# A change to a kernel

A Trainium2 kernel in raw Bass. Each change is traced through the code before it is run; then its result is given, and at the end why.

## The inputs

From the reference program:

~~~python
D_MODEL = 1024
BATCH = 1
SEQ = 256
DEPTH = 1
CHUNK = 64
MIX_WIDTH = D_MODEL
CONV_WIDTH = MIX_WIDTH // 2
CONV_KSIZE = 31
RW_WIDTH = MIX_WIDTH - CONV_WIDTH
RW_HEAD_DIM = 64
RW_HEADS = RW_WIDTH // RW_HEAD_DIM
LORA_W = 64
LORA_A = 64
LORA_G = 128
RW_PROJ = 3 * RW_WIDTH + LORA_W + LORA_A + LORA_G
IN_PROJ = 2 * CONV_WIDTH + RW_PROJ
PEER_HEADS = 8
PEER_NKEYS = 128
PEER_TOPK = 16
PEER_QDIM = 256
PEER_N_EXPERTS = PEER_NKEYS * PEER_NKEYS
PEER_TOKEN_BLOCK = 128
ALPHA = (2.0 * DEPTH) ** 0.25
BETA = (8.0 * DEPTH) ** -0.25
LN_EPS = 1e-5
GN_EPS = 64e-5
MEM_LEN = 256
HEAD_DIM = 64
EPS = 1e-6
CONV_CH = D_MODEL // 4
MOBA_WIDTH = D_MODEL // 2
N_MOBA_HEADS = MOBA_WIDTH // HEAD_DIM
GLA_WIDTH = D_MODEL // 4
N_GLA_HEADS = 4
GLA_DV = GLA_WIDTH // N_GLA_HEADS
GLA_DK = GLA_DV // 2
GLA_KEY_WIDTH = N_GLA_HEADS * GLA_DK
GLA_GATE_RANK = 16
GLA_GATE_NORMALIZER = 16.0
GLA_CHUNK = 64
MOBA_BLOCK = 256
MOBA_TOPK = 3
MOBA_QCHUNK = 32
CONV_K = 3
N_XATTN_HEADS = 4
def setup_inputs(seed=0):
    out = dict(first_inputs(seed))
    for name, value in second_inputs(seed + 1).items():
        if name != "x":
            out[name + "_2"] = value
    return out
def setup_inputs(seed=0):
    import zlib
    import numpy as np
    out = dict(_drawn_inputs(seed))
    spreads = {}
    factors = {'cond_b': 3.762,
     'conv_b': 6.8,
     'conv_ln_g': 8.0,
     'conv_ln_b': 8.0,
     'rw_w2': 8.0,
     'rw_a0': 8.0,
     'rw_kk': 8.0,
     'rw_ka': 7.241,
     'rw_rk': 3.635,
     'rw_lnx_g': 8.0,
     'rw_lnx_b': 8.0,
     'sc_conv_b_2': 6.086,
     'gla_b_gate_2': 8.0,
     'gla_norm_g_2': 3.992,
     'norm_xattn_g_2': 8.0,
     'norm_mem_g_2': 7.272,
     'ffn_conv_b_2': 23.459,
     'norm_ffn_g_2': 8.0}
    for name, (base, spread) in spreads.items():
        noise = np.random.default_rng([zlib.crc32(name.encode()), seed]).standard_normal(out[name].shape)
        drawn = base * np.exp(spread * noise) if base else spread * noise
        out[name] = __import__('jax').numpy.asarray(drawn.astype(out[name].dtype))
    for name, factor in factors.items():
        out[name] = (out[name] * factor).astype(out[name].dtype)
    return out
~~~

## The kernel

This version passes the check below. Parts that the changes do not touch are left out, as marked.

~~~python
from contextlib import ExitStack
import math
import concourse.bass as bass
from concourse import mybir
F32 = mybir.dt.float32
U32 = mybir.dt.uint32
F32R = mybir.dt.float32r
ALU = mybir.AluOpType
ACT = mybir.ActivationFunctionType
AX = mybir.AxisListType.X
P = 128
SEQ = 256
D = 1024
NT = SEQ // P
KD = D // P
CHUNK = 64
# ... lines 17 to 21 left out
NHEAD = 8
HD = 64
NKEYS = 128
PEER_H = 8
TOPK = 16
# ... lines 27 to 29 left out
LOWEST = -3.0e38
FF = 2752
FF_PAIRS = -(-FF // P)
PROJ = ("gqk", "v1", "q0", "ch", "q1", "k0", "k1", "v0", "gv", "go", "cc", "cb")
SLOTS = 4
SLOT = 4096
# ... lines 36 to 42 stand in the diff
MOD_BESIDE = {2: 4, 4: 5, 8: 6, 16: 7}
LEVELS = (2, 4, 8, 16, 32)
TAPS_BESIDE = {2: 2, 4: 3, 8: 3}
PAIR_HEADS = ((0, 2), (1, 3), (4, 6), (5, 7))
# ... lines 47 to 49 left out
FIRST_SCORES = (("query", 0), ("scores", 0), ("query", 1), ("query", 2), ("scores", 1), ("query", 3), ("scores", 2), ("scores", 3))
def second_row(n, r, j):
    return r == 1 and (j, n) != (0, PEER_H)
def v_buffer(n, r, j):
    return second_row(n, r, j), j, second_row(n, r, j) and j == 0 and n > PEER_H
# ... lines 55 to 59 left out
QUERY_OF_HALF = ((4, 0), (4, 1), (5, 0), (5, 1), None, (6, 0), (6, 1), (7, 0), (7, 1), None)
QUERIES_BESIDE = [[("query", *q)] if q else [] for q in QUERY_OF_HALF]
for _s, _q in enumerate(QUERY_OF_HALF):
# ... lines 63 to 68 stand in the diff
    return [(("mod", b), "dve" if b < 4 else "act")]
JOBS = [(("c_T",), "act")]
for _b in (2, 0):
# ... lines 72 to 143 left out
    bank_of, before = {}, {}
    job_in, kept, turn = [None] * BANKS, set(), 0
    for job, _ in JOBS:
# ... lines 147 to 186 left out
    RAW_AT.append((COLS, sum(n for _, n in _tile)))
# ... lines 188 to 211 left out
def block_kernel(nc, A, out):
    ctx = ExitStack()
    with ctx:
        sems, counts = {}, {}
        def sem(name):
            if name not in sems:
                sems[name] = ctx.enter_context(nc.semaphore(name))
            return sems[name]
        def sb(name, shape, dt=F32):
            return ctx.enter_context(nc.sbuf_tensor(name, shape, dt))
        PS = ctx.enter_context(nc.psum_tensor("banks", [P, BANKS, 512], F32))
        mm_done = sem("mm_done")
        emptied = {"act": sem("emptied_by_act"), "dve": sem("emptied_by_dve"), "dots": sem("u_free"), "conv": sem("conv_ready")}
# ... lines 225 to 237 left out
        def computed(eng, *name):
            eng.wait_ge(mm_done, number[name] + 1)
        def was_emptied(eng, *name):
            by, n = turn[name]
            eng.wait_ge(emptied[by], n)
# ... lines 243 to 250 left out
        ident = sb("ident", [P, P])
        zeros = sb("zeros", [P, P])
        ones = sb("ones", [P, P])
        mean_all = sb("mean_all", [P, P])
# ... lines 255 to 258 left out
        spread = sb("spread", [P, P])
        level, earlier_c, ident_c = masks[:, 0:6, :], masks[:, 6:8, :], masks[:, 8, :]
        alibi = sb("alibi", [P, 3 * P])
        iota = sb("iota", [P, TOPK])
# ... lines 263 to 268 left out
        st = sb("st", [P, 64])
# ... lines 270 to 274 left out
        arena = sb("arena", [P, ARENA])
# ... lines 276 to 329 left out
        keysT = ring[:, 2, 0:2 * PEER_H * P].rearrange("p (a b) -> p a b", b=P)
        q_of = ring[:, 2, 2 * PEER_H * P:2 * PEER_H * P + 4 * SEQ].rearrange("p (a b c) -> p a b c", a=2, b=2)
        memx = ring[:, 2, 0:NT * D].rearrange("p (a b) -> p a b", b=D)
        memT = ring[:, 2, NT * D:].rearrange("p (a b) -> p a b", b=SEQ)
        s12 = at(0, NT * PEER_H + 1, 2 * NKEYS)
        u_rows, v_rows = at(4352, 8, D), at(12544, 8, D)
        diag = at(20736, 2, 8, P)
        def v_row(n, r, j):
            if not second_row(n, r, j):
                return v_rows[:, j, :]
            if j == 0:
                return mem_kv[:, :] if n < PEER_H else ring[:, 1, D:2 * D]
            return ring[:, 0, (j - 1) * D:j * D] if j < 4 else ring[:, 3, (j - 4) * D:(j - 3) * D]
# ... lines 343 to 348 stand in the diff
        cand = at(TK + 256, TOPK, TOPK)
        hit = at(TK + 512, 2, TOPK, TOPK)
        SM = 22784
        best = at(SM, 2, TOPK)
        best_i = at(SM + 32, 2 * TOPK).bitcast(U32).rearrange("p (a b) -> p a b", b=TOPK)
        best_f = at(SM + 64, 2, TOPK)
        sc = at(SM + 96, TOPK)
        sc_i = at(SM + 112, TOPK).bitcast(U32)
        half_i = at(SM + 128, 2 * TOPK).bitcast(U32).rearrange("p (a b) -> p a b", b=TOPK)
        half_f = at(SM + 160, 2, TOPK)
        picked = at(SM + 192, 2, TOPK)
        gate_e = at(SM + 224, TOPK)
# ... lines 361 to 364 left out
        stage = at(SM + 864, 2 * TOPK).bitcast(U32).rearrange("p (a b) -> p a b", b=TOPK)
        experts = at(SM + 304, (NT * PEER_H + 1) * TOPK).bitcast(U32)
        gates = at(SM + 592, (NT * PEER_H + 1) * TOPK)
# ... lines 368 to 385 left out
        hi_proj = parts("hi_proj", arena_at + 4 * 19808, 3, KD, 2 * P)
        hi_lr = parts("hi_lr", arena_at + 4 * 28000, KD, 16)
        xn2 = at(5632, NT, D)
# ... lines 389 to 397 left out
        top, total = at(28128, NHEAD, NT), at(28144, NHEAD, NT)
# ... lines 399 to 455 left out
        for name, s, _ in BLOCKS:
# ... lines 457 to 459 left out
        def slot(*name):
            return ring[:, place[name][0], :]
        def low(*name):
            return low_slot[place[name][0]][:, :]
        def proj_columns(memory, name):
            block, c = {"cb": (0, 0), "cc": (0, 256), "ch": (1, 0), "q0": (1, 256), "q1": (2, 0), "k0": (2, 256), "k1": (3, 0),
                        "v0": (3, 256), "v1": (4, 0), "gqk": (4, 256), "gv": (5, 0), "go": (5, 256)}[name]
            return memory("w_in_2", block)[:, 0:KD * 512].rearrange("p (k n) -> p k n", n=512)[:, :, c:c + 256], block
        def in_columns(memory, kind, i):
            block = i // 2 + (0 if kind == "in_conv" else 2)
            n, c = (256, 0) if (kind, i) == ("in_rw", 6) else (512, i % 2 * 256)
            return memory("w_in", block)[:, 0:KD * n].rearrange("p (k n) -> p k n", n=n)[:, :, c:c + 256], block
        def loaded(eng, *name):
            s, n, _ = place[name]
            eng.wait_ge(slot_in[s], n)
        def own_steps(eng, own):
            last = [own, 0]
            def signal(ins, s, n=1):
                counts[id(s)] = counts.get(id(s), 0) + n
                ins.then_inc(s, n)
                last[:] = [s, counts[id(s)]]
# ... lines 481 to 486 left out
        block = ctx.enter_context(nc.Block())
        @block.sync
        def _(sp):
# ... lines 490 to 492 left out
            for name, s, free_after in BLOCKS:
# ... lines 494 to 501 left out
                if name == ("w_lr",):
                    sp.wait_ge(v_in(LAST, 1, 7), 16 * v_landings(LAST, 1, 7))
                for dst, src in loads:
                    sp.dma_start(dst, src).then_inc(slot_in[s], 16)
# ... lines 506 to 510 left out
        def _(pool):
# ... lines 512 to 542 left out
            for i in range(2):
                step(g.affine_select(out=earlier[:, i, :], in_=same_head[:, :], pattern=[[1, P]], compare_op=ALU.is_ge,
                                     fill=0.0, base=i - 1, channel_multiplier=-1))
# ... lines 546 to 578 left out
            def add_taps(n):
                for k in range(tap["k"], tap["k"] + n):
                    pool.wait_ge(sem("tap_ready"), k)
                    signal(g.tensor_tensor(conv[:, 2:4, :], conv[:, 2:4, :], taps(k), ALU.add), sem("taps_added"))
# ... lines 583 to 596 left out
            def copy_rows(n):
                pool.wait_ge(sem("experts_ready"), n + 1)
                g.tensor_copy(stage[:, n % 2, :], experts[:, n * TOPK:(n + 1) * TOPK]).then_inc(sem("staged"), 1)
            def gather(n):
                pool.wait_ge(sem("staged"), n + 1)
                for r in range(2):
# ... lines 603 to 609 left out
                    for j in range(8):
                        if last_use(n, r, j):
                            pool.wait_ge(sem("v_free"), last_use(n, r, j))
# ... lines 613 to 628 left out
        def _(pe):
            state_of = {"n": 0}
            def early(*name):
                for job in JOB_BEFORE[name]:
                    was_emptied(pe, *job)
                return bank(*name)
# ... lines 635 to 641 left out
            def done(ins):
                ins.then_inc(mm_done, 1)
# ... lines 644 to 657 left out
            def transposes(b, tiles):
                for i, v in enumerate(tiles):
                    last = nc.tensor.transpose(b[0:v.shape[1], i * P:i * P + v.shape[0]], v, ident[0:v.shape[0], 0:v.shape[0]])
                return last
# ... lines 662 to 743 left out
            def copies_T(name):
                if name == "v":
                    src = lambda j, t: v_[:, j, t * P:(t + 1) * P]
                    was_emptied(pe, "in_rw", 5)
                elif name == "kkd":
                    pe.wait_ge(sem("kr_ready"), 1)
                    src = lambda j, t: kr[:, j, t, 0, :]
                else:
                    pe.wait_ge(sem(name + "_ready"), 1)
                    src = lambda j, t, a=(kend if name == "kend" else bend): a[:, j, t * P:(t + 1) * P]
# ... lines 754 to 923 left out
            def next_state(c):
# ... lines 925 to 930 left out
                src = psi[:, 0, :, :] if c == 1 else state[:, 0, :, :]
# ... lines 932 to 948 left out
            for t in range(NT):
# ... lines 950 to 953 left out
                for c in range(max(2 * t, 1), 2 * t + 2):
                    src = psi[:, 0, :, :] if c == 1 else state[:, c - 2, :, :]
                    half = CHUNK * (c % 2)
# ... lines 957 to 1002 left out
            def scores(h, t):
                b = begin("scores", h, t)
                was_emptied(pe, "query", h, t)
                for half in range(2):
                    last = mm(b[:, half * NKEYS:(half + 1) * NKEYS], q_of[:, h % 2, half, t * P:(t + 1) * P], keysT[:, half * PEER_H + h, :],
                              start=True, stop=True)
                done(last)
            def place_h2(t):
                for i, job in enumerate(JOB_BEFORE["h2_P", t]):
                    was_emptied(pe, *job)
                    last = mm(h2_banks[t][:, i * 512:i * 512 + 512], ident[:, :], h2[:, t, i * 512:i * 512 + 512], start=True, stop=True)
                last.then_inc(sem("h2_placed"), 1)
            for t in range(NT):
# ... lines 1016 to 1020 left out
                for what, h in FIRST_SCORES:
                    if (what, h, t) == ("query", 1, 0):
                        place_h2(0)
                    query(h, t) if what == "query" else scores(h, t)
            fill = masks[:, 0:8, :].rearrange("p a b -> p (a b)")
# ... lines 1026 to 1039 stand in the diff
                for what, h, t in QUERIES_BESIDE[2 * n + r]:
                    query(h, t) if what == "query" else scores(h, t)
            def memory(r):
                w = weights(512, "wkv")
                if r == 0:
# ... lines 1045 to 1050 left out
                    loaded(pe, "wkv")
# ... lines 1052 to 1057 left out
            for t in range(NT):
                acc = [early("y2", t, i) for i in range(2)]
                for i in range(2):
                    mm(acc[i], zeros[:, :], fill, start=True, stop=False)
                if t == 0:
                    for n in range(HEADS_BESIDE):
                        sum_v(n, acc, lambda r, n=n: queries_beside(n, r))
                    place_h2(1)
                else:
                    sum_v(t * PEER_H, acc, memory)
                acc = [begin("y2", t, i) for i in range(2)]
                head = t * PEER_H + 1 if t else HEADS_BESIDE
                with pe.Fori(head, LAST if t else PEER_H) as n:
# ... lines 1071 to 1085 stand in the diff
                p = PROJ.index(name)
                pe.wait_ge(sem("proj_split"), p + 2)
                hi, lo = hi_proj[:, p % 3, :, :], proj_columns(low, name)[0]
                for e in range(2):
                    for k in range(KD):
                        if name in ("v0", "v1", "gv"):
                            tok = slice(e * P, (e + 1) * P)
                            s, m = (hi_h[:, k, tok], lo_h[:, k, tok]), (hi[:, k, :], lo[:, k, :])
                        else:
                            f = slice(e * P, (e + 1) * P)
# ... lines 1096 to 1098 left out
            b = begin("proj", "lr")
            pe.wait_ge(sem("proj_split"), 1)
            lo = low("w_lr")[:, 0:KD * 16].rearrange("p (k n) -> p k n", n=16)
# ... lines 1102 to 1252 left out
            acc = {(t, i): begin("down", t, i) for t in range(NT) for i in range(2)}
            def down(kt, t, i):
                n = min(P, FF - kt * P)
                w = low("down", kt // 4)[0:n, (kt % 4) * D:(kt % 4 + 1) * D]
                tok, half = slice(t * P, (t + 1) * P), slice(i * 512, i * 512 + 512)
# ... lines 1258 to 1273 left out
        def _(act):
# ... lines 1275 to 1297 left out
            for e, tile in enumerate(RAW_TILES):
                at_ = 0
                for name, n in tile:
# ... lines 1301 to 1303 left out
                    elif name in ("ffn_a", "ffn_g"):
                        f0, full = (0 if name == "ffn_a" else FF), FF // P
                        for q in range(4):
                            src = A["ffn_conv_b_2"][0] if q == 0 else A["ffn_conv_w_2"][0, q - 1]
# ... lines 1308 to 1311 left out
                    else:
                        flat = A[name]
                        while len(flat.shape) > 1:
                            flat = flat.rearrange("a b -> (a b)") if len(flat.shape) == 2 else flat.rearrange("a b c -> (a b) c")
# ... lines 1316 to 1323 left out
            for e in range(5):
                if e >= 3:
                    act.wait_ge(sem("raw_zero"), 2)
                for dst, src in loads[e]:
                    act.dma_start(dst, src).then_inc(params_in, 16)
# ... lines 1329 to 1333 left out
            for i in range(2):
                for t in range(NT):
                    k, tok = slice(4 * i, 4 * i + 4), slice(t * P, (t + 1) * P)
                    was_emptied(act, "x_T", t, i)
                    signal(fn(hi_h1[:, k, tok], hT[:, k, tok], ACT.Copy), sem("h1_high"))
            def in_high(p):
                w, block = in_columns(slot, *SPLIT_IN[p])
# ... lines 1341 to 1343 left out
                signal(fn(hi_in[p % 3][:, :, :], w, ACT.Copy), sem("in_high"))
# ... lines 1345 to 1490 left out
            def query(h, t):
# ... lines 1492 to 1495 left out
                empty(fn(q_of[:, h % 2, :, t * P:(t + 1) * P], b, ACT.Copy), "query", h, t)
            def scores(h, t):
                computed(act, "scores", h, t)
                empty(fn(s12[:, h + PEER_H * t, :], bank("scores", h, t)[:, 0:2 * NKEYS], ACT.Copy), "scores", h, t)
            def soft(heads):
                act.wait_ge(sem("best_ready"), heads)
                fn(gate_e, sc, ACT.Exp, bias=st[:, 50:51], accum_out=st[:, 51:52]).then_inc(sem("soft_ready"), 1)
            def gate_diagonals(n, r):
                act.wait_ge(sem("gates_ready"), n + 1)
                act.nop(nofuse=True)
                act.drain()
                for j in range(8):
                    fn(gate_diag[:, j, :], ident[:, :], ACT.Copy, scale=gates[:, bass.ds(n * TOPK + (8 * r + j), 1)])
            def activate(n, between=None):
                for r in range(2):
                    act.wait_ge(sem("u_free"), n * 16 + 8 * (r + 1))
                    fn(gz[:, r, :], z[:, r, :], ACT.Gelu).then_inc(sem("gelu_ready"), 1)
# ... lines 1513 to 1522 stand in the diff
                            soft(n + 2)
                    elif r == 0:
                        gate_diagonals(n, 1)
                    if between:
                        between(r)
            def queries_beside(n, r):
                for what, h, t in QUERIES_BESIDE[2 * n + r]:
                    query(h, t) if what == "query" else scores(h, t)
            input_T(0)
            std(1, 0)
            for what, h in FIRST_SCORES:
                query(h, 0) if what == "query" else scores(h, 0)
                if (what, h) == ("query", 1):
                    soft(1)
                elif (what, h) == ("scores", 1):
                    std(1, 0)
            input_T(1)
            for what, h in FIRST_SCORES:
                query(h, 1) if what == "query" else scores(h, 1)
# ... lines 1542 to 1562 left out
            for t in range(NT):
                if t:
                    for tm in range(NT):
                        std(tm, 2, 1.0 / D)
                    activate(t * PEER_H, memory)
                with act.Fori(HEADS_BESIDE if t == 0 else t * PEER_H + 1, PEER_H if t == 0 else LAST) as n:
                    activate(n)
# ... lines 1570 to 1592 stand in the diff
                    dst, scale = {"q0": (q2[:, 0:2, :], HD ** -0.5), "q1": (q2[:, 2:4, :], HD ** -0.5), "k0": (k2[:, 0:2, :], 1.0),
                                  "k1": (k2[:, 2:4, :], 1.0), "v0": (v2[:, :, 0:256], 1.0), "v1": (v2[:, :, 256:512], 1.0),
                                  "gqk": (gqk, 1.0), "gv": (gv, 1.0), "cb": (cb, 1.0), "ch": (ch2, 1.0)}[name]
                    computed(act, "proj", name)
                    empty(fn(dst, bank("proj", name).rearrange("p (a b) -> p a b", a=2), ACT.Copy, scale=scale), "proj", name)
            computed(act, "proj", "lr")
            empty(fn(glr[0:16, :], bank("proj", "lr")[0:16, 0:SEQ], ACT.Copy), "proj", "lr")
            project("gqk")
            proj_high(3)
# ... lines 1602 to 1609 left out
            proj_high(4)
# ... lines 1611 to 1629 left out
            def out2_high(i):
# ... lines 1631 to 1633 left out
                signal(fn(hi_out[i][:, :, :], w, ACT.Copy), sem("out2_high"))
            def mixed_high(n):
                act.wait_ge(sem("mix2_ready"), n)
                k = (slice(6, 8), slice(0, 2))[n - 1]
                signal(fn(hi_y2[:, k, :], y2T[:, k, :], ACT.Copy), sem("y2_high"))
# ... lines 1639 to 1648 left out
            for j in range(NPAIR):
                computed(act, "att_o", j)
                signal(fn(hi_y2[:, 2 + j, :], bank("att_o", j)[:, 0:SEQ], ACT.Copy), sem("att_o_high"))
# ... lines 1652 to 1655 left out
            def up_high(i):
# ... lines 1657 to 1661 left out
                signal(fn(hi_w[:, i % 4, :, 0:n], w, ACT.Copy), sem("up_high"))
# ... lines 1663 to 1713 left out
            def ff_high(i):
                n = min(P, FF - i * P)
                act.wait_ge(sem("ff_ready"), i + 1)
                signal(fn(hi_ff[0:n, i, :], ffT[0:n, i, :], ACT.Copy), sem("ff_high"))
# ... lines 1718 to 1743 left out
        def _(dve):
# ... lines 1745 to 1765 left out
            def mean_and_variance(t):
                signal(v.bn_aggr(st[:, 2 * t:2 * t + 2], st[:, 8 + 12 * t:20 + 12 * t]), sem("var_ready"))
            def centred(dst, src, t):
                return v.tensor_scalar(dst, src, st[:, 2 * t:2 * t + 1], st[:, 6 + t:7 + t], ALU.subtract, ALU.mult)
            def mean_square(junk, src, t):
                signal(v.scalar_tensor_tensor(out=junk, in0=src, scalar=1.0, in1=src, op0=ALU.mult, op1=ALU.mult,
                                              accum_out=st[:, 2 * t + 1:2 * t + 2]), sem("var_ready"))
# ... lines 1773 to 1789 left out
            for i in range(2):
                half = slice(i * 512, i * 512 + 512)
# ... lines 1792 to 1804 left out
            for n, (i, t) in enumerate((i, t) for i in range(2) for t in range(NT)):
                k, tok = slice(4 * i, 4 * i + 4), slice(t * P, (t + 1) * P)
                dve.wait_ge(sem("h1_high"), n + 1)
                signal(v.tensor_tensor(lo_h1[:, k, tok], hT[:, k, tok], hi_h1[:, k, tok], ALU.subtract), sem("h1_split"))
            def in_low(p):
                (w, _), (dst, _) = in_columns(slot, *SPLIT_IN[p]), in_columns(low, *SPLIT_IN[p])
                dve.wait_ge(sem("in_high"), p + 1)
                signal(v.tensor_tensor(dst, w, hi_in[p % 3][:, :, :], ALU.subtract), sem("in_split"))
# ... lines 1813 to 1859 left out
            signal(v.tensor_tensor(sig_w, cum, sig_w, ALU.subtract), sem("cum_ready"))
# ... lines 1861 to 1902 left out
            for t in range(NT):
# ... lines 1904 to 1916 left out
                signal(v.tensor_tensor(invT[:, t, :, :], invT[:, t, :, :], heads(ident_c), ALU.add), sem("inv_start"))
# ... lines 1918 to 1975 left out
            signal(v.tensor_tensor(conv, conv, conv_r.unsqueeze(1).to_broadcast([P, 4, SEQ]), ALU.mult), sem("conv_n_ready"))
# ... lines 1977 to 1991 left out
            def norm(dst, src, t, gain, shift_, stats=True):
# ... lines 1993 to 1999 left out
                return v.scalar_tensor_tensor(out=dst, in0=dst, scalar=st[:, 6 + t:7 + t], in1=shift_, op0=ALU.mult, op1=ALU.add)
            def add_gated(name, gate, t, alpha=ALPHA):
                for i in range(2):
                    half = slice(i * 512, i * 512 + 512)
                    computed(dve, name, t, i)
                    empty(v.tensor_tensor(h2[:, t, half], bank(name, t, i), gate[:, half], ALU.mult), name, t, i)
                    settled()
                    step(v.scalar_tensor_tensor(out=x[:, t, half], in0=x[:, t, half], scalar=alpha, in1=h2[:, t, half], op0=ALU.mult,
                                                op1=ALU.add))
# ... lines 2009 to 2013 left out
            for t in range(NT):
                add_gated("out1", gate1, t)
                step(norm(x[:, t, :], x[:, t, :], t, ln1_g, ln1_b, stats=False))
# ... lines 2017 to 2124 stand in the diff
            settled()
            for j in range(V_ON_DVE):
                dve.wait_ge(v_in(LAST, 1, j), 16 * v_landings(LAST, 1, j))
                if j == 0:
                    step(v.tensor_scalar(y_dve, v_row(LAST, 1, j), aw[:, j:j + 1], None, ALU.mult))
                else:
                    step(v.scalar_tensor_tensor(out=y_dve, in0=v_row(LAST, 1, j), scalar=aw[:, j:j + 1], in1=y_dve, op0=ALU.mult,
                                                op1=ALU.add))
                settled()
            step(v.tensor_tensor(y_dve, y_dve, gate2, ALU.mult))
            settled()
# ... lines 2136 to 2148 stand in the diff
                    g = col[:, COL[gain] + 4 * i:COL[gain] + 4 * i + 4].unsqueeze(2).to_broadcast([P, 4, P])
                    empty(v.tensor_tensor(hT[:, 4 * i:4 * i + 4, t * P:(t + 1) * P],
                                          bank(name, t, i).rearrange("p (a b) -> p a b", b=P), g, ALU.mult), name, t, i)
            def residual(name, t, *halves):
                for i in halves or range(2):
                    half = slice(i * 512, i * 512 + 512)
                    computed(dve, name, t, i)
                    empty(v.tensor_tensor(x[:, t, half], x[:, t, half], bank(name, t, i), ALU.add), name, t, i)
                settled()
            n_h = {"n": 0}
            def low_h(t):
                for i in range(2):
                    k, tok = slice(4 * i, 4 * i + 4), slice(t * P, (t + 1) * P)
                    n_h["n"] += 1
                    dve.wait_ge(sem("h_high"), n_h["n"])
                    signal(v.tensor_tensor(lo_h[:, k, tok], hT[:, k, tok], hi_h[:, k, tok], ALU.subtract), sem("h_split"))
            def proj_low(p):
                (w, _), (dst, _) = proj_columns(slot, PROJ[p]), proj_columns(low, PROJ[p])
                dve.wait_ge(sem("proj_high"), p + 2)
                signal(v.tensor_tensor(dst, w, hi_proj[:, p % 3, :, :], ALU.subtract), sem("proj_split"))
            def up_low(i):
                dve.wait_ge(sem("up_high"), i + 1)
                c, n = (i % 2) * P, min(P, FF - i * P)
                w, dst = (b.rearrange("p (a n) -> p a n", n=256)[:, :, c:c + n] for b in (slot("up", i // 2), low("up", i // 2)))
                signal(v.tensor_tensor(dst, w, hi_w[:, i % 4, :, 0:n], ALU.subtract), sem("up_split"))
# ... lines 2174 to 2182 stand in the diff
            empty(v.tensor_scalar(g_b, bank("gate")[:, 0:SEQ], col_of("gla_b_gate_2", 0), None, ALU.add), "gate")
            settled()
            signal(v.scalar_tensor_tensor(out=g_l, in0=g_b, scalar=-1.0, in1=g_b, op0=ALU.mult, op1=ALU.max), sem("gate_abs_ready"))
            proj_low(3)
            dve.wait_ge(sem("gate_log_ready"), 1)
            step(v.scalar_tensor_tensor(out=g_b, in0=g_b, scalar=0.0, in1=g_e, op0=ALU.min, op1=ALU.subtract))
            settled()
            signal(v.tensor_tensor_scan(g_l, restart[:, :], g_b, 0.0, ALU.mult, ALU.add), sem("gate_cum_ready"))
            proj_low(4)
            dve.wait_ge(sem("gate_decay_ready"), 1)
            was_emptied(dve, "proj", "gqk")
# ... lines 2194 to 2197 left out
            g_end = chunks(g_e)[:, :, CHUNK - 1:CHUNK].to_broadcast([P, NCH, CHUNK])
# ... lines 2199 to 2212 left out
            signal(v.tensor_reduce(top[:, :, 1], sc2[:, :, P:3 * P], AX, ALU.max, negate=True), sem("att_max_ready"))
# ... lines 2214 to 2221 left out
            for c in range(NCH - 1):
# ... lines 2223 to 2225 left out
                if c == 0:
                    signal(v.memset(st[:, 60:61], 0.0), sem("gla_state_ready"))
                else:
                    e = (c + 1) * CHUNK - 1
                    signal(v.scalar_tensor_tensor(out=g_s[:, c, :], in0=g_s[:, c - 1, :], scalar=g_e[:, e:e + 1], in1=g_u,
                                                  op0=ALU.mult, op1=ALU.add), sem("gla_state_ready"))
# ... lines 2232 to 2236 left out
            empty(v.tensor_tensor(cpad[:, :, 2:], bank("proj", "cc").rearrange("p (a b) -> p a b", a=2), ch2, ALU.mult), "proj", "cc")
# ... lines 2238 to 2247 left out
            def out2_low(i):
                dve.wait_ge(sem("out2_high"), i + 1)
                w, dst = (m("w_out_2", i).rearrange("p (k n) -> p k n", n=512) for m in (slot, low))
                signal(v.tensor_tensor(dst, w, hi_out[i][:, :, :], ALU.subtract), sem(f"out2_split_{i}"))
            def mixed_low(n):
                dve.wait_ge(sem("y2_high"), n)
                k = (slice(6, 8), slice(0, 2))[n - 1]
                signal(v.tensor_tensor(lo_y2[:, k, :], y2T[:, k, :], hi_y2[:, k, :], ALU.subtract), sem("y2_split"))
# ... lines 2256 to 2310 left out
            def down_low(kt):
# ... lines 2312 to 2314 left out
                signal(v.tensor_tensor(dst, w, hi_down[0:n, down_part(kt), :], ALU.subtract), sem("down_split"))
            def ff_low(i):
                dve.wait_ge(sem("ff_high"), i + 1)
                n = min(P, FF - i * P)
                signal(v.tensor_tensor(lo_ff[0:n, i, :], ffT[0:n, i, :], hi_ff[0:n, i, :], ALU.subtract), sem("ff_split"))
# ... lines 2320 to 2375 left out
~~~

## The check

Each version is built for the chip and then run in the instruction-level simulator with its race detector on. The run must end, and the outputs must be finite and agree with the reference within bounds. A version can fail by a data race, a semaphore race, a deadlock, NaN or inf, wrong values, a read of memory that it has not written, or a refusal by the build. The simulator fills memory that was never written with NaN and refuses most reads of bytes that still belong to an earlier tile.

## Change 1, to the kernel above

~~~diff
--- before.py
+++ after.py
@@ -36,7 +36,8 @@
 BANKS = 8
 PARAM_LOADS = 37
 LAST = SEQ // P * PEER_H - 1
-V_ON_DVE = 3
+V_ON_DVE = 4
+WARM = 5
 RW_ORDER = (6, 2, 3, 0, 1, 4, 5)
 SPLIT_IN = (("in_conv", 3), ("in_conv", 0), ("in_conv", 1), ("in_rw", 6), ("in_rw", 2), ("in_rw", 3))
 MOD_ORDER = (2, 0, 3, 1, 4, 5, 6, 7, 8, 9, 10, 11)
@@ -63,6 +64,7 @@
     if _q:
         QUERIES_BESIDE[_s + 1].append(("scores", *_q))
 HEADS_BESIDE = len(QUERIES_BESIDE) // 2
+PICK_STEPS = 17
 def part_jobs(b):
     return [(("modp", b), "dve")]
 def modulation_jobs(b):
@@ -343,6 +345,7 @@
         def v_in(n, r, j):
             return sem(f"v_in_b{j}" if second_row(n, r, j) else f"v_in_{j}")
         xn1, y_dve = at(0, NT, D), at(2048, D)
+        r_diag = (spread, mean_all)
         ln2_g, ln2_b = (hT[:, 4 * i:4 * i + 4, :].rearrange("p a b -> p (a b)") for i in range(2))
         TK = 23808
         tk = at(TK, 2, NKEYS)
@@ -1026,14 +1029,22 @@
             def sum_v(n, acc, between=None, head=None):
                 head = n if head is None else head
                 for r in range(2):
-                    first = V_ON_DVE if isinstance(n, int) and (n, r) == (LAST, 1) else 0
+                    ends = isinstance(n, int) and (n, r) == (LAST, 1)
+                    first = V_ON_DVE if ends else 0
+                    if ends:
+                        b = early("mix_T", 0, 0)
+                        for _ in range(WARM):
+                            mm(b[:, :], zeros[:, :], fill, start=True, stop=True)
                     for j in range(first, 8):
                         pe.wait_ge(v_in(head, r, j), n * 16 + 16 * (v_landings(head, r, j) - head))
                         if j % 4 == 0 or j == first:
                             pe.wait_ge(sem("diag_ready"), n * 4 + (2 * r + j // 4 + 1))
                         for i in range(2):
-                            last = mm(acc[i], diag[:, r, j, :], v_row(head, r, j)[:, i * 512:(i + 1) * 512], start=False, stop=False)
-                        last.then_inc(sem("v_free"), 1)
+                            last = mm(acc[i], diag[:, r, j, :], v_row(head, r, j)[:, i * 512:(i + 1) * 512], start=False, stop=ends and j == 7)
+                            if ends and j == 7:
+                                done(last)
+                        if not (ends and j == 7):
+                            last.then_inc(sem("v_free"), 1)
                     if between:
                         between(r)
             def queries_beside(n, r):
@@ -1071,15 +1082,19 @@
                     sum_v(n, acc, head=head)
                 if t:
                     sum_v(LAST, acc)
+                    continue
                 for i in range(2):
                     done(mm(acc[i], zeros[:, :], fill, start=False, stop=True))
-            def normed(name, t, src=xn2):
+            def normed(name, t):
                 pe.wait_ge(sem(name + "_ready"), t + 1)
                 for i in range(2):
                     b = begin(name, t, i)
-                    done(transposes(b, [src[:, t, (4 * i + q) * P:(4 * i + q + 1) * P] for q in range(4)]))
-            for t in range(NT):
-                normed("mix_T", t, xn1)
+                    for q in range(4):
+                        last = mm(b[:, q * P:(q + 1) * P], x[:, t, (4 * i + q) * P:(4 * i + q + 1) * P], r_diag[t][:, :], start=True,
+                                  stop=True)
+                    done(last)
+            for t in range(NT):
+                normed("mix_T", t)
             was_emptied(pe, "mix_T", 1, 1)
             def proj(name):
                 b = begin("proj", name)
@@ -1513,10 +1528,11 @@
                     act.drain()
                     if not isinstance(n, int) or n * 2 + r > 1:
                         act.wait_ge(sem("v_free"), n * 16 + 8 * (r - 1))
-                    for j in range(8):
+                    first = V_ON_DVE if isinstance(n, int) and (n, r) == (LAST, 1) else 0
+                    for j in range(first, 8):
                         ins = fn(diag[:, r, j, :], gate_diag[:, j, :], ACT.Copy, scale=gz[:, r, j:j + 1])
                         if j % 4 == 3:
-                            ins.then_inc(sem("diag_ready"), 1)
+                            ins.then_inc(sem("diag_ready"), 2 if first else 1)
                     if not (isinstance(n, int) and n == LAST):
                         gate_diagonals(n + r, 1 - r)
                         if r == 0:
@@ -1570,23 +1586,24 @@
             activate(LAST)
             std(0, 2, 1.0 / D)
             std(1, 0)
+            def proj_high(p):
+                w, block = proj_columns(slot, PROJ[p])
+                loaded(act, "w_in_2", block)
+                if p >= 3:
+                    computed(act, "proj", PROJ[p - 3])
+                signal(fn(hi_proj[:, p % 3, :, :], w, ACT.Copy), sem("proj_high"))
+            loaded(act, "w_lr")
+            signal(fn(hi_lr[:, :, :], slot("w_lr")[:, 0:KD * 16].rearrange("p (k n) -> p k n", n=16), ACT.Copy), sem("proj_high"))
+            proj_high(0)
             std(1, 2, 1.0 / D)
             def high_h(name, t):
                 for i in range(2):
                     k, tok = slice(4 * i, 4 * i + 4), slice(t * P, (t + 1) * P)
                     was_emptied(act, name, t, i)
                     signal(fn(hi_h[:, k, tok], hT[:, k, tok], ACT.Copy), sem("h_high"))
-            def proj_high(p):
-                w, block = proj_columns(slot, PROJ[p])
-                loaded(act, "w_in_2", block)
-                if p >= 3:
-                    computed(act, "proj", PROJ[p - 3])
-                signal(fn(hi_proj[:, p % 3, :, :], w, ACT.Copy), sem("proj_high"))
             for t in range(NT):
                 high_h("mix_T", t)
-            loaded(act, "w_lr")
-            signal(fn(hi_lr[:, :, :], slot("w_lr")[:, 0:KD * 16].rearrange("p (k n) -> p k n", n=16), ACT.Copy), sem("proj_high"))
-            for p in range(3):
+            for p in (1, 2):
                 proj_high(p)
             def project(*names):
                 for name in names:
@@ -2017,108 +2034,144 @@
                 settled()
                 if t == 0:
                     signal(norm(h2[:, t, :], x[:, t, :], t, scale2, shift2), sem("h2_ready"))
-            def pick(m):
-                v.tensor_copy(tk.rearrange("p a b -> p (a b)"), s12[:, bass.ds(m, 1), :].rearrange("p a b -> p (a b)"))
-                v.drain()
+            flat = cand.rearrange("p a b -> p (a b)")
+            def pick_scores(m):
+                def chosen(k):
+                    dve.wait_ge(sem("picked"), m * PICK_STEPS + k)
+                v.tensor_copy(tk.rearrange("p a b -> p (a b)"), s12[:, bass.ds(m, 1), :].rearrange("p a b -> p (a b)")
+                              ).then_inc(sem("picked"), 1)
+                yield
                 for top in range(2):
                     e = slice(8 * top, 8 * top + 8)
-                    for half in range(2):
-                        v.max(best[:, half, e], tk[:, half, :])
-                    v.drain()
-                    for half in range(2):
-                        v.max_index(best_i[:, half, e], best[:, half, e], tk[:, half, :])
+                    chosen(3 * top + 1)
+                    v.max(best[:, 0, e], tk[:, 0, :])
+                    v.max(best[:, 1, e], tk[:, 1, :]).then_inc(sem("picked"), 1)
+                    yield
+                    chosen(3 * top + 2)
+                    v.max_index(best_i[:, 0, e], best[:, 0, e], tk[:, 0, :])
+                    v.max_index(best_i[:, 1, e], best[:, 1, e], tk[:, 1, :]).then_inc(sem("picked"), 1)
+                    yield
                     if top == 0:
-                        v.drain()
-                        for half in range(2):
-                            v.match_replace(tk[:, half, :], best[:, half, e], tk[:, half, :], LOWEST)
-                        v.drain()
-                v.drain()
+                        chosen(3)
+                        v.match_replace(tk[:, 0, :], best[:, 0, e], tk[:, 0, :], LOWEST)
+                        v.match_replace(tk[:, 1, :], best[:, 1, e], tk[:, 1, :], LOWEST).then_inc(sem("picked"), 1)
+                        yield
+                chosen(6)
                 v.tensor_tensor(cand, best[:, 0, :].unsqueeze(2).to_broadcast([P, TOPK, TOPK]),
                                 best[:, 1, :].unsqueeze(1).to_broadcast([P, TOPK, TOPK]), ALU.add)
-                v.tensor_copy(best_f, best_i)
-                v.drain()
-                flat = cand.rearrange("p a b -> p (a b)")
-                for top in range(2):
-                    e = slice(8 * top, 8 * top + 8)
-                    v.max(sc[:, e], flat)
-                    v.drain()
-                    v.max_index(sc_i[:, e], sc[:, e], flat)
-                    if top == 0:
-                        v.tensor_scalar(st[:, 50:51], sc[:, 0:1], -1.0, None, ALU.mult)
-                        v.drain()
-                        v.match_replace(flat, sc[:, e], flat, LOWEST)
-                        v.drain()
-                v.drain()
+                v.tensor_copy(best_f, best_i).then_inc(sem("picked"), 1)
+                yield
+                chosen(7)
+                v.max(sc[:, 0:8], flat).then_inc(sem("picked"), 1)
+                yield
+                chosen(8)
+                v.tensor_scalar(st[:, 50:51], sc[:, 0:1], -1.0, None, ALU.mult)
+                v.max_index(sc_i[:, 0:8], sc[:, 0:8], flat).then_inc(sem("picked"), 1)
+                yield
+            def pick_experts(m):
+                def chosen(k):
+                    dve.wait_ge(sem("picked"), m * PICK_STEPS + k)
+                chosen(9)
+                v.match_replace(flat, sc[:, 0:8], flat, LOWEST).then_inc(sem("picked"), 1)
+                yield
+                chosen(10)
+                v.max(sc[:, 8:16], flat).then_inc(sem("picked"), 1)
+                yield
+                chosen(11)
+                v.max_index(sc_i[:, 8:16], sc[:, 8:16], flat).then_inc(sem("picked"), 1)
+                yield
+                chosen(12)
                 v.tensor_scalar(half_i[:, 0, :], sc_i, 4, None, ALU.logical_shift_right).then_inc(sem("best_ready"), 1)
-                v.tensor_scalar(half_i[:, 1, :], sc_i, TOPK - 1, None, ALU.bitwise_and)
-                v.drain()
-                v.tensor_copy(half_f, half_i)
-                v.drain()
+                v.tensor_scalar(half_i[:, 1, :], sc_i, TOPK - 1, None, ALU.bitwise_and).then_inc(sem("picked"), 1)
+                yield
+                chosen(13)
+                v.tensor_copy(half_f, half_i).then_inc(sem("picked"), 1)
+                yield
+                chosen(14)
                 v.tensor_tensor(hit, half_f.unsqueeze(3).to_broadcast([P, 2, TOPK, TOPK]),
-                                iota[:, :].unsqueeze(1).unsqueeze(1).to_broadcast([P, 2, TOPK, TOPK]), ALU.is_equal)
-                v.drain()
-                v.tensor_tensor(hit, hit, best_f.unsqueeze(2).to_broadcast([P, 2, TOPK, TOPK]), ALU.mult)
-                v.drain()
-                v.tensor_reduce(picked, hit, AX, ALU.add)
-                v.drain()
+                                iota[:, :].unsqueeze(1).unsqueeze(1).to_broadcast([P, 2, TOPK, TOPK]), ALU.is_equal
+                                ).then_inc(sem("picked"), 1)
+                yield
+                chosen(15)
+                v.tensor_tensor(hit, hit, best_f.unsqueeze(2).to_broadcast([P, 2, TOPK, TOPK]), ALU.mult).then_inc(sem("picked"), 1)
+                yield
+                chosen(16)
+                v.tensor_reduce(picked, hit, AX, ALU.add).then_inc(sem("picked"), 1)
+                yield
+                chosen(17)
                 v.scalar_tensor_tensor(out=experts[:, bass.ds(m * TOPK, TOPK)], in0=picked[:, 0, :], scalar=float(NKEYS),
                                        in1=picked[:, 1, :], op0=ALU.mult, op1=ALU.add).then_inc(sem("experts_ready"), 1)
+                yield
+            def finish(steps):
+                for _ in steps:
+                    pass
             def weigh_head(m):
                 dve.wait_ge(sem("soft_ready"), m + 1)
                 v.reciprocal(st[:, 51:52], st[:, 51:52])
                 v.drain()
                 v.tensor_scalar(gates[:, bass.ds(m * TOPK, TOPK)], gate_e, st[:, 51:52], None, ALU.mult
                                 ).then_inc(sem("gates_ready"), 1)
-            def dots(n, t, between=None, after=None):
-                if isinstance(n, int) and n % PEER_H == 0:
+            def dots(n, t, beside=(None, None), after=None):
+                if n % PEER_H == 0:
                     dve.wait_ge(sem("h2_placed"), t + 1)
                 for r in range(2):
-                    if not (isinstance(n, int) and n == 0):
+                    if n:
                         dve.wait_ge(sem("gelu_ready"), n * 2 + (r - 1))
                     for j in range(8):
+                        if (r, j) == (1, 7) and n < LAST:
+                            weigh_head(n + 1)
+                        if beside[r]:
+                            next(beside[r])
                         dve.wait_ge(sem(f"u_in_{j}"), n * 32 + 16 * (r + 1))
                         ins = v.scalar_tensor_tensor(out=u_rows[:, j, :], in0=u_rows[:, j, :], scalar=1.0, in1=h2_banks[t],
                                                      op0=ALU.mult, op1=ALU.mult, accum_out=z[:, r, j:j + 1])
                         ins.then_inc(sem("u_free"), 1)
-                    if isinstance(n, int) and n == LAST:
-                        continue
-                    if r == 0:
-                        if between:
-                            between()
-                        pick(n + 1)
-                        if after:
-                            after()
-                    else:
-                        weigh_head(n + 1)
+                    if beside[r]:
+                        finish(beside[r])
+                    if (n, r) == (0, 0):
+                        finish(pick_experts(1))
+                        was_emptied(dve, "scores", 2, 0)
+                    if r == 0 and after:
+                        after()
             was_emptied(dve, "scores", 0, 0)
-            pick(0)
+            finish(pick_scores(0))
+            finish(pick_experts(0))
             weigh_head(0)
             signal(norm(h2[:, 1, :], x[:, 1, :], 1, scale2, shift2), sem("h2_ready"))
-            for n in range(HEADS_BESIDE + 1):
-                dots(n, 0, lambda n=n: was_emptied(dve, "scores", n + 1, 0))
-            was_emptied(dve, "scores", 7, 0)
+            was_emptied(dve, "scores", 1, 0)
+            dots(0, 0, (pick_scores(1), pick_scores(2)))
+            for n in range(1, HEADS_BESIDE + 1):
+                was_emptied(dve, "scores", n + 2, 0)
+                dots(n, 0, (pick_experts(n + 1), pick_scores(n + 2)))
             def after_peer(t, alpha=ALPHA):
                 dve.wait_ge(sem("rows2_in"), 32)
                 add_gated("y2", gate2, t, alpha)
                 step(norm(x[:, t, :], x[:, t, :], t, ln2_g, ln2_b, stats=False))
                 settled()
-            with dve.Fori(HEADS_BESIDE + 1, PEER_H) as n:
-                dots(n, 0)
             was_emptied(dve, "scores", 7, 1)
+            for n in range(HEADS_BESIDE + 1, PEER_H):
+                dots(n, 0, (pick_experts(n + 1), pick_scores(n + 2)))
             loaded(dve, "mem")
             for t in range(NT):
                 mean_square(ring[:, 2, (NT + t) * D:(NT + t + 1) * D], memx[:, t, :], t)
             for t in range(NT):
                 rstd(t)
                 signal(v.tensor_scalar(memx[:, t, :], memx[:, t, :], st[:, 6 + t:7 + t], None, ALU.mult), sem("memn_ready"))
-            dots(PEER_H, 1, after=lambda: after_peer(0))
-            with dve.Fori(PEER_H + 1, LAST) as n:
-                dots(n, 1)
+            dots(PEER_H, 1, (pick_experts(PEER_H + 1), pick_scores(PEER_H + 2)), lambda: after_peer(0))
+            for n in range(PEER_H + 1, LAST - 1):
+                dots(n, 1, (pick_experts(n + 1), pick_scores(n + 2)))
+            dots(LAST - 1, 1, (pick_experts(LAST), None))
             dots(LAST, 1)
-            def normed_input(t):
+            def normed_input(t, between=None):
                 mean_square(xn1[:, t, :], x[:, t, :], t)
+                if between:
+                    between()
                 rstd(t)
-                signal(v.tensor_scalar(xn1[:, t, :], x[:, t, :], st[:, 6 + t:7 + t], None, ALU.mult), sem("mix_T_ready"))
+                signal(v.tensor_scalar(r_diag[t][:, :], ident[:, :], st[:, 6 + t:7 + t], None, ALU.mult), sem("mix_T_ready"))
+            def lr_low():
+                dve.wait_ge(sem("proj_high"), 1)
+                w, dst = (m("w_lr")[:, 0:KD * 16].rearrange("p (k n) -> p k n", n=16) for m in (slot, low))
+                signal(v.tensor_tensor(dst, w, hi_lr[:, :, :], ALU.subtract), sem("proj_split"))
             normed_input(0)
             dve.wait_ge(sem("gelu_ready"), 2 * LAST + 2)
             step(v.tensor_tensor(aw, gz[:, 1, :], gates[:, LAST * TOPK + 8:LAST * TOPK + 16], ALU.mult))
@@ -2136,13 +2189,13 @@
             step(v.scalar_tensor_tensor(out=x[:, 1, :], in0=x[:, 1, :], scalar=ALPHA, in1=y_dve, op0=ALU.mult, op1=ALU.add))
             settled()
             after_peer(1, 1.0)
-            normed_input(1)
+            normed_input(1, lr_low)
             def rms(t, junk=xn2):
                 mean_square(junk[:, t, :], x[:, t, :], t)
                 rstd(t)
             def scaled(name, t):
                 rms(t)
-                signal(v.tensor_scalar(xn2[:, t, :], x[:, t, :], st[:, 6 + t:7 + t], None, ALU.mult), sem(name + "_ready"))
+                signal(v.tensor_scalar(r_diag[t][:, :], ident[:, :], st[:, 6 + t:7 + t], None, ALU.mult), sem(name + "_ready"))
             def gained(name, gain, t):
                 for i in range(2):
                     computed(dve, name, t, i)
@@ -2174,9 +2227,6 @@
             for t in range(NT):
                 gained("mix_T", "norm_mix_g_2", t)
                 low_h(t)
-            dve.wait_ge(sem("proj_high"), 1)
-            w, dst = (m("w_lr")[:, 0:KD * 16].rearrange("p (k n) -> p k n", n=16) for m in (slot, low))
-            signal(v.tensor_tensor(dst, w, hi_lr[:, :, :], ALU.subtract), sem("proj_split"))
             for p in range(3):
                 proj_low(p)
             computed(dve, "gate")
~~~

### Trace

1. The diff, in order:
   - Constants: `V_ON_DVE` 3→4, `WARM = 5`, `PICK_STEPS = 17`.
   - `r_diag = (spread, mean_all)`: two constant tiles get a second use.
   - `sum_v`: warm matmuls into the bank of `mix_T 0 0`. In (LAST,1), j=7 signals `mm_done` twice instead of `v_free` once. A `continue` skips the old closing matmuls for t=1.
   - `normed`: four matmuls of `x` with `r_diag[t]` replace transposes of `xn1`/`xn2`.
   - ACT `activate`: diagonals 4..7 only at (LAST,1), with `diag_ready` += 2.
   - ACT: the `hi_lr` copy and `proj_high(0)` move in front of `std(1, 2)`.
   - DVE: `pick` becomes generators on semaphore `picked`, interleaved with the dots. `Fori` is unrolled and `weigh_head` moves before dot (1,7).
   - DVE: `normed_input` and `scaled` write `r_diag`; `lr_low` moves inside `normed_input(1)`.

2. `diag_ready` at the end. PE: first=4, and j=4 waits n*4+2+1+1 = 64. ACT reaches 62 after (15,0), then j=7 adds 2, giving 64. No PE wait asks for 63. Diagonals 4..7 are all written before that increment, on ACT's FIFO. Closed.

3. The y2 completion for t=1. At j=7, i=0 is the last write to `acc[0]` and i=1 the last to `acc[1]`; each does `done(last)`, in the order (1,0), (1,1), two increments as before. The `continue` removes exactly the two old ones. The zero matmul with start=True precedes. Could the warm matmuls harm a sum? They clear bits only in their own bank, and `early` waits until the previous job there is emptied. The allocator lines are left out. If that job were h2, its release is u_free, which the diagonals of this half need anyway. The warm matmuls signal nothing.

4. `v_free` at the end. Before: 240+8+5 = 253. Now: 240+8+3 = 251. ACT's last wait is 15*16+0 = 240. Pool's `last_use` and SP's slot releases are left out. No printed line asks for more than 251.

5. Counting `picked`. `pick_scores`: copy 1, max 2, index 3, replace 4; for top=1 `chosen(4)`, max 5, `chosen(5)`, index 6; `chosen(6)`, cand and best_f 7; max 8; index 9. `pick_experts`: 10 replace, 11 max, 12 index, 13 halves, 14 half_f, 15 and 16 hit, 17 reduce; `chosen(17)` then the expert write. The total is 17 = `PICK_STEPS`. Head 2 starts at 34, after head 1 finished. Each generator has nine yields: eight `next`, the rest in `finish`; no StopIteration.

6. Do pairs such as `v.max(best[:, 0, e])` followed by a signalled second max leave the first uncovered? The Trainium skill gives VectorE a strict FIFO queue, and a semaphore wait is its remedy for same-engine read-after-write. The second instruction's completion therefore covers the first. The same holds for the unwaited `half_i[:, 0]` and for `st[:, 50:51]`, which precedes the max_index that gives 9.

7. Order of heads. n=0: scores(1) in r=0, then experts(1) finished, then scores(2) in r=1. n=1: experts(2), scores(3). n=7: experts(8), scores(9). n=13: experts(14), scores(15). n=14: experts(15), None. n=15: none. Every head is picked once, in sequence. Shared buffers: `tk` was last read by index 6, and a wait for 6 follows it. `best_f` was last read by the second hit, waited by `chosen(16)`. `cand` and `sc_i` are finished by 12 and 13. Next head's copy writes only `tk`, which is idle.

8. ACT reads `sc` and `st[50]` in `soft(n+2)` for head n+1. Does scores(n+2) overwrite `sc` too soon? Its eighth step, `v.max(sc[:, 0:8], flat)`, falls at j=7 of r=1. At (1,7) `weigh_head(n + 1)` comes first and waits `soft_ready` n+2. `st[50]` comes in the ninth step, later still. For n=0, r=0, scores(1) overwrites head 0's `sc` after `weigh_head(0)`. `sc[:, 8:16]` for head n+1 is written in r=0 after `weigh_head(n)`. `gate_e` is rewritten only after best_ready n+2, with gates_ready n+1 already waited by `gate_diagonals(n,1)`. Closed exactly at j=7.

9. Does the earlier `weigh_head` deadlock? It needs ACT's soft(n+2), issued in activate(n), r=0, after u_free ≥ 16n+8 and v_free ≥ 16n-8. Its best_ready n+2 comes from experts(n+1), finished at the end of r=0. Nothing there needs dot 16 of head n. `gate_diagonals(n+1,0)` comes after u_free 16n+16 and finds the gates written. For LAST, `n < LAST` skips it.

10. Score rows in `s12`. For n from 1 to 5, head n+2 is waited before dots(n). QUERY_OF_HALF puts scores(4,0) at half (0,1), (5,0) at (1,1), (6,0) at (3,0), (7,0) at (4,0). The DVE waits are before dots 2, 3, 4, 5, each after the dots that release that half. Scores(7,1) is at (4,1), waited after dots(5). Rows 8 to 15 are then present, since heads 0..6 of t=1 precede it on ACT. Each head is waited before its row is copied; the highest row is 15 of 17.

11. Unrolled DVE against `Fori` elsewhere: all thresholds are absolute. u_free, gelu_ready and u_in keep their formulae. h2_placed is waited at n=0 and n=8. `after_peer(0)` still sits after r=0 of head 8, with best_ready 10 already given, so ACT can reach its std.

12. `V_ON_DVE = 4`: `v_row(LAST,1,3)` is `ring[:, 0, 2*D:3*D]`, read by DVE after its own `v_in` wait; PE starts at 4. No row is counted twice or dropped. Slot 0 already had rows 1 and 2 read by DVE, so its release had to cover DVE; that release line is left out.

13. `normed`: out = x.T @ diag(r), [128 features, 128 tokens], four disjoint 128-column ranges of a bank, each start=True. Clearing bits is harmless because nothing accumulates. Operands are SBUF, output PSUM, one bank. Is `x` finished? `after_peer` and `residual` end with `settled()` before the stat, and the diagonal's signal follows. Overwrite: `gained` waits `computed` for both halves, so later writes to `x` and `r_diag` follow PE's reads. `ident` off-diagonal zeros times finite r give zeros, and x is finite. Whether `spread` or `mean_all` has a reader after the PEER section stands in omitted lines; no printed line reads them.

14. `proj_high(0)` early. If its elements take four bytes, hi_proj[0] covers words 19808..21856 and overlaps `v_rows` 7 (19712..20736) and `diag` (20736..). PE reads those in (LAST,0). What orders ACT behind it? `std(1, 0)` on ACT precedes it; it serves after_peer(1), whose statistics follow `computed(dve, "y2", 1, i)`, hence PE's last sum. The body of `std` is omitted, but it must await those statistics. `gates` and `gz` lie outside slice 0 or were read before. DVE then reads `x`, `st` and the ln2 rows in `hT`, none of it in slice 0. hi_lr ends at 28128, where `top` begins.

15. `lr_low` waits proj_high ≥ 1. ACT gives it after std(1,0) and `loaded w_lr`, before `std(1,2)`. DVE issues mean_square first and takes rstd afterwards, so no cycle forms. proj_split order stays lr, then 0, 1, 2; proj_high gives 1, 2, 3, 4 as `p + 2` expects.

16. Weighing. The riskiest new access is the DVE overwrite of `sc` under ACT's softmax, closed by `weigh_head(n + 1)` at (1,7). The next is hi_proj[0] over `diag`, closed by `std(1, 0)`. What remains rests on omitted lines: later readers of the two constants, slot releases and the previous owner of the warm bank. No printed line leads to a fault, so the forecast is that the version will pass.

Verdict before the run: it passes the check (chance of passing: 79 in 100).

### Result

The version passed the check. It also gave the right result on a Trainium2 chip.

## Why change 1 passed

A near version failed with a data race:

~~~text
RaceCondition: Single-core race (core 0)
WRITE(arena) without proper synchronization with prior op READ(arena) which is Activation instruction #260, but this WRITE is only synchronized with Activation instructions through #223.
Prior Instruction I-8205 : ACT Activation wait:S[best_ready]>=2 out=[dt.float32@arena_set+23008:[[28160, 128], [1, 16]], dt.float32@st_set+51:[[64, 128], [1, 1]]] in=[dt.float32@arena_set+22880:[[28160, 128], [1, 16]], dt.float32@st_set+50:[[64, 128], [1, 1]], 1, 0] func=ActivationFunctionType.Exp  update:S[soft_ready]++1
[cut]
~~~

From that version to this one:

~~~diff
--- before.py
+++ after.py
@@ -2113,10 +2113,12 @@
                                 ).then_inc(sem("gates_ready"), 1)
             def dots(n, t, beside=(None, None), after=None):
-                if isinstance(n, int) and n % PEER_H == 0:
+                if n % PEER_H == 0:
                     dve.wait_ge(sem("h2_placed"), t + 1)
                 for r in range(2):
-                    if not (isinstance(n, int) and n == 0):
+                    if n:
                         dve.wait_ge(sem("gelu_ready"), n * 2 + (r - 1))
                     for j in range(8):
+                        if (r, j) == (1, 7) and n < LAST:
+                            weigh_head(n + 1)
                         if beside[r]:
                             next(beside[r])
@@ -2127,14 +2129,9 @@
                     if beside[r]:
                         finish(beside[r])
-                    if isinstance(n, int) and n == LAST:
-                        continue
-                    if r == 0:
-                        if isinstance(n, int) and n == 0:
-                            finish(pick_experts(1))
-                            was_emptied(dve, "scores", 2, 0)
-                        if after:
-                            after()
-                    else:
-                        weigh_head(n + 1)
+                    if (n, r) == (0, 0):
+                        finish(pick_experts(1))
+                        was_emptied(dve, "scores", 2, 0)
+                    if r == 0 and after:
+                        after()
             was_emptied(dve, "scores", 0, 0)
             finish(pick_scores(0))
~~~

The place most easily broken is `sc`, one buffer shared by successive heads. In `dots(n)` with r=1, the eighth `next` of `pick_scores(n + 2)` writes `sc[:, 0:8]`, while ACT's Exp for head n+1 may still be reading all of `sc`. The passing version issues `weigh_head(n + 1)` at `(r, j) == (1, 7)`, before that `next`. Its `dve.wait_ge(sem("soft_ready"), m + 1)` becomes n+2, the count that this Exp raises. The ninth step, which rewrites `st[:, 50:51]`, comes later still.

The near version called `weigh_head(n + 1)` only after `finish(beside[r])`, so the whole of scores(n+2) ran without that wait. Its message names the reader: the Exp behind `best_ready` >= 2, that is head 1. Its input is at 22880 = 22784+96, which is `sc`, and its output at 23008 is `gate_e`. The writer is not named; it is likely `v.max(sc[:, 0:8], flat)` of head 2 in `dots(0)`, which was ordered with ACT only through #223, not #260.

The deciding rule comes from the message and the code: a write needs a wait that covers the other engine's last read. The skill's overview of independent engines agrees.

The trace in hindsight. The forecast was right. Step 8 decided it: the eighth `next` falls at j=7, and `weigh_head(n + 1)` waits `soft_ready` n+2 before it, exactly the order that the near version lacked. Recounted: `picked` 9+8=17, `diag_ready` 62+2=64, `v_free` 240+8+3=251, and scores(7,0) at half (4,0).

Steps 3, 4, 12, 13 and 14 rested on left-out lines: the warm bank's owner, slot releases, later readers of `spread` and `mean_all`, and the body of `std`. The pass settles these for the simulator. The correct chip output supports them but does not prove every ordering there.

To carry over. When a serial computation is split into steps and interleaved so that the next item starts before the previous one is consumed, find the step that first overwrites each shared single buffer. Check that the wait that covers the other engine's last read is issued before that step, not after the loop.
